# A change to a kernel

A Trainium2 kernel in Tile. Each change is traced through the code before it is run; then its result is given, and at the end why.

## The inputs

From the reference program:

~~~python
D_MODEL = 1024
BATCH = 1
SEQ = 256
DEPTH = 1
HEAD_DIM = 64
DIL_GROUPS = ((128, 1), (512, 4), (2048, 16))
A_HEADS_PER_GROUP = 4
A_HEADS = A_HEADS_PER_GROUP * len(DIL_GROUPS)
A_OUT = A_HEADS_PER_GROUP * HEAD_DIM
B_HEADS = 4
B_V_DIM = 2 * HEAD_DIM
B_OUT = B_HEADS * B_V_DIM
C_HEADS = 4
C_OUT = C_HEADS * HEAD_DIM
IDX_HEADS = 8
IDX_DIM = 64
TOPK_MAX = 256
D_FF = 2816
NUM_BUCKETS = 32
MAX_DISTANCE = 2048
BIAS_HEADS = A_HEADS + B_HEADS + C_HEADS
Q_BLOCK = 128
RMS_EPS = 1e-6
A_QKV_COLS = 3 * A_HEADS * HEAD_DIM
B_QK_COLS = 4 * B_HEADS * HEAD_DIM
B_V_COLS = B_HEADS * B_V_DIM
C_COLS = C_HEADS * HEAD_DIM + 2 * HEAD_DIM
IDX_COLS = IDX_HEADS * IDX_DIM + IDX_DIM + IDX_HEADS
GATE_COLS = 3 * D_MODEL
N_IN = A_QKV_COLS + B_QK_COLS + B_V_COLS + C_COLS + IDX_COLS + GATE_COLS
DEPTH_2 = 2
MEM_LEN = 256
MLA_HEADS = 8
MLA_NOPE = 64
MLA_ROPE = 32
MLA_V = 64
MLA_Q_RANK = 384
MLA_KV_RANK = 256
ROPE_BASE = 10000.0
NSA_HEADS = 8
NSA_KV_HEADS = 2
NSA_DH = 64
def setup_inputs(seed=0):
    out = dict(first_inputs(seed))
    for name, value in second_inputs(seed + 1).items():
        if name != "x":
            out[name + "_2"] = value
    return out
def setup_inputs(seed=0):
    import zlib
    import numpy as np
    out = dict(_drawn_inputs(seed))
    spreads = {}
    factors = {'diff_lambda': 6.145,
     'ffn2_norm': 3.001,
     'ln_in_g_2': 2.715,
     'ln_mem_g_2': 8.0,
     'ln_mem_b_2': 5.563,
     'mla_cq_g_2': 8.0,
     'mla_ckv_g_2': 8.0,
     'nsa_pe_k_2': 8.0,
     'nsa_w1_k_2': 3.304,
     'nsa_b1_k_2': 8.0,
     'nsa_w2_k_2': 3.446,
     'nsa_pe_v_2': 8.0,
     'nsa_b1_v_2': 8.0,
     'ffn_conv_b_2': 6.474}
    for name, (base, spread) in spreads.items():
        noise = np.random.default_rng([zlib.crc32(name.encode()), seed]).standard_normal(out[name].shape)
        drawn = base * np.exp(spread * noise) if base else spread * noise
        out[name] = __import__('jax').numpy.asarray(drawn.astype(out[name].dtype))
    for name, factor in factors.items():
        out[name] = (out[name] * factor).astype(out[name].dtype)
    return out
~~~

## The kernel

This version passes the check below. Parts that the changes do not touch are left out, as marked.

~~~python
import math
from contextlib import ExitStack
import numpy as np
import concourse.bacc as bacc
import concourse.bass as bass
import concourse.tile as tile
from concourse import bass_utils, mybir
F32 = mybir.dt.float32
F32R = mybir.dt.float32r
BF16 = mybir.dt.bfloat16
AF = mybir.ActivationFunctionType
ALU = mybir.AluOpType
AX = mybir.AxisListType.X
S = 256
D = 1024
DFF = 2816
NEG = -float(2.0 ** 100)
SENT = -3.0e38
ALPHA = 4.0 ** 0.25
DIL = ((128, 1), (512, 4), (2048, 16))
P = 128
NRAW, NSPLIT, NPT, CV = 2, 4, 4, 512
def cols(*rs):
    return np.concatenate([np.arange(a, b) for a, b in rs])
def weight_plan():
# ... lines 26 to 34 left out
    c0 = bv + 512
# ... lines 36 to 48 left out
    for l in range(2):
        L = str(l)
# ... lines 51 to 62 left out
    return plan
def pack_weight(inp, entry):
    src, layer, groups, kc = entry
    if isinstance(src, tuple):
# ... lines 67 to 84 left out
VEC = ["ffn1_norm", "mix_norm", "ffn2_norm", "ln_in_g_2", "ln_in_b_2", "ln_mem_g_2", "ln_mem_b_2"]
VEC_L = ["ln1_g_2", "ln1_b_2", "ln2_g_2", "ln2_b_2", "ln3_g_2", "ln3_b_2"]
def rel_bucket(dist):
    n = np.maximum(dist, 0)
    nf = np.maximum(n, 1).astype(np.float32)
    large = 16 + (np.log(nf / np.float32(16)) / np.float32(math.log(128)) * np.float32(16)).astype(np.int32)
    return np.where(n < 16, n, np.minimum(large, 31))
# ... lines 92 to 132 left out
def pack(inp):
    arrays, where = {}, {}
    arrays["x"] = inp["x"].reshape(2, P, D)
    arrays["mem"] = inp["mem_2"].reshape(2, P, D)
    for name, entry in weight_plan().items():
        arrays["w_" + name], where[name] = pack_weight(inp, entry)
    rows = [inp[v].reshape(D) for v in VEC]
    for l in range(2):
        rows += [inp[v][l] for v in VEC_L]
    arrays["vec"] = np.stack(rows)
    arrays["rel_bias"] = inp["rel_bias"]
    arrays["dlam"] = inp["diff_lambda"].reshape(1, 256)
    qk = inp["qk_gain"].reshape(6, 64).T
    arrays["qkg"] = np.concatenate([np.concatenate([qk, qk], axis=0), inp["diff_out_norm"].reshape(P, 1)], axis=1)
    lps = []
    for l in range(2):
        parts = [inp["mla_cq_g_2"][l].reshape(3, P).T, inp["mla_ckv_g_2"][l].reshape(2, P).T,
                 inp["nsa_b1_k_2"][l].reshape(P, 1), inp["nsa_b1_v_2"][l].reshape(P, 1)]
        for s in "kv":
            pe = inp["nsa_pe_" + s + "_2"][l].T
            parts.append(np.concatenate([pe, pe], axis=0))
        w2 = inp["nsa_w2_k_2"][l]
        parts += [w2, w2, inp["nsa_w2_v_2"][l]]
        cw = np.concatenate([inp["ffn_conv_w_2"][l], inp["ffn_conv_b_2"][l][None]], axis=0)
        parts.append(cw.reshape(4, 44, P).transpose(2, 0, 1).reshape(P, 176))
        lps.append(np.concatenate(parts, axis=1))
# ... lines 159 to 167 left out
class Kern:
    def __init__(self, tc, ctx, a, where):
        self.tc, self.nc, self.a, self.where = tc, tc.nc, a, where
        nc = self.nc
        pool = lambda n, b=1, **k: ctx.enter_context(tc.tile_pool(name=n, bufs=b, **k))
        self.cst = pool("cst")
        self.wp = pool("wp")
        self.act = pool("act")
        self.tmp = pool("tmp", 2)
        self.sm = pool("sm", 8)
        self.ps = pool("ps", 2, space=bass.MemoryType.PSUM)
        self.X = [self.act.tile([P, D], F32, name=f"X{t}") for t in range(2)]
        self.xT = [self.act.tile([P, 8, S], F32R, name="xT" + x) for x in "hl"]
        nc.sync.dma_start(self.X[0], a["x"][0])
        self.ident = self.const("ident", [P, P], F32)
        self.mhalf = self.cst.tile([P, 16], F32, name="mhalf")
        nc.vector.memset(self.mhalf, -0.5)
        self.deferred = []
        self.jobs = []
    def gain_first(self, wk):
        nc, v = self.nc, self.a["vec"]
        row = wk.tile([1, D], F32, name="row", bufs=1)
        nc.sync.dma_start(row, bass.AP(tensor=v.tensor, offset=v.offset, ap=[[0, 1], [1, D]]))
        ones = wk.tile([1, P], F32, name="ones", bufs=1)
        nc.vector.memset(ones, 1.0)
        g = [self.acc() for n in range(2)]
        for n in range(2):
            nc.tensor.matmul(g[n], ones, row[:, n * 512:n * 512 + 512], start=True, stop=True)
        return g
    def const(self, name, shape, dt, pool=None):
        t = (pool or self.cst).tile(shape, dt, name="c_" + name)
        self.nc.sync.dma_start(t, self.a["c_" + name])
        return t
    def acc(self, shape=(P, 512)):
        return self.ps.tile(list(shape), F32, name="acc", tag="acc", bufs=4)
    def mm(self, shape=(P, 512)):
        return self.ps.tile(list(shape), F32, name="mm", tag="mm", bufs=2)
    def tp(self, shape=(P, 512)):
        return self.ps.tile(list(shape), F32, name="tp", tag="tp", bufs=2)
    def small(self, n, name="sm"):
        return self.sm.tile([P, n], F32, name=name, tag=f"sm{n}")
    def later(self, f):
        if f is not None:
            self.deferred.append(f)
    def flush(self):
        fs, self.deferred = self.deferred, []
        for f in fs:
            f()
    def fill(self, n=1):
        for _ in range(n):
            if self.jobs:
                self.jobs.pop(0)()
# ... lines 220 to 222 left out
        live = []
        def stage(g):
            nonlocal done, used
            ok = next(g, None) is not None
            done += 1
            while used < len(fills) and used * total < done * len(fills):
                fills[used]()
                used += 1
            return ok
# ... lines 232 to 240 left out
    def piece(self, name, i, pool=None):
        nc = self.nc
        off, n, width = self.where[name][i]
        src = self.a["w_" + name]
        raw = self.wp.tile([P, 2048], F32, name="wraw", tag="wraw", bufs=NRAW)
        hi, lo = [(pool or self.wp).tile([P, 2048], F32R, name="w" + x, tag="w" + x, bufs=2 if pool else NSPLIT)
                  for x in ("hi", "lo")]
        cut = n // 2 if name == "ffn1_gu" and i < 2 else n
        for j in range(0, n, cut):
            nc.sync.dma_start(raw[:, j:j + cut],
                              bass.AP(tensor=src.tensor, offset=src.offset + off + j, ap=[[n, P], [1, cut]]))
        for j in range(0, n, CV):
            e = min(n, j + CV)
            self.split(hi[:, j:e], lo[:, j:e], raw[:, j:e])
        v = lambda z: z[:, :n].rearrange("p (c n) -> p c n", n=width)
        return v(hi), v(lo)
    def product(self, out, pairs, first=True, last=True):
        n = len(pairs)
        for i, (x, y) in enumerate(((0, 0), (0, 1), (1, 0))):
            for j, (L, R) in enumerate(pairs):
                self.nc.tensor.matmul(out, L[x], R[y], start=first and i == j == 0, stop=last and i == 2 and j == n - 1)
    def split(self, hi, lo, src):
        self.nc.scalar.activation(hi, src, AF.Copy)
        self.nc.vector.tensor_tensor(lo, src, hi, op=ALU.subtract)
    def gain(self, i):
        g = self.act.tile([P, D], F32, name="gain", tag="gain", bufs=2)
        v = self.a["vec"]
        self.nc.sync.dma_start(g, bass.AP(tensor=v.tensor, offset=v.offset + i * D, ap=[[0, P], [1, D]]))
        return g
    def power(self, src, scale, eps):
        n = src.shape[-1]
        v = self.small(n, "pv")
        self.nc.vector.tensor_scalar(v, src, scale, eps, op0=ALU.mult, op1=ALU.add)
        r = self.small(n, "pr")
        self.nc.gpsimd.tensor_tensor(r, v, self.mhalf[:, :n], op=ALU.pow)
        return r
    def rms_x(self, t, g):
        nc = self.nc
        xn = self.tmp.tile([P, D], F32, name="xn", tag="xn")
        ss = self.small(1, "ss")
        nc.scalar.activation(xn, self.X[t], AF.Square, accum_out=ss)
        r = self.power(ss, 1.0 / D, 1e-6)
        for j in range(2):
            sl = slice(j * 512, j * 512 + 512)
            nc.vector.scalar_tensor_tensor(xn[:, sl], self.X[t][:, sl], r, g[j], op0=ALU.mult, op1=ALU.mult)
        return xn
    def layer_norm(self, x, g, b):
        nc = self.nc
        st = self.sm.tile([P, 2, 6], F32, name="st", tag="st")
        for j in range(2):
            nc.vector.bn_stats(st[:, j], x[:, j * 512:j * 512 + 512])
        mv = self.small(2, "mv")
        nc.vector.bn_aggr(mv, st)
        r = self.power(mv[:, 1:2], 1.0, 1e-5)
        for j in range(2):
            sl = slice(j * 512, j * 512 + 512)
            nc.vector.scalar_tensor_tensor(x[:, sl], x[:, sl], mv[:, 0:1], g[:, sl], op0=ALU.subtract, op1=ALU.mult)
            nc.vector.scalar_tensor_tensor(x[:, sl], x[:, sl], r, b[:, sl], op0=ALU.mult, op1=ALU.add)
        return x
    def transpose(self, src, n):
        p = self.tp((P, n, P))
        for c in range(n):
            self.nc.tensor.transpose(p[:, c], src[:, c * P:(c + 1) * P], self.ident)
        return p
    def to_xT(self, t, src, dst=None):
        hi, lo = self.half(dst or self.xT, t)
        for j in range(2):
            p = self.transpose(src[:, j * 512:j * 512 + 512], 4)
            self.split(hi[:, j * 4:j * 4 + 4], lo[:, j * 4:j * 4 + 4], p)
    def half(self, xT, t):
        return [z[:, :, t * P:t * P + P] for z in xT]
    def hand_over(self, srcs, fills=1, both=False):
        self.to_xT(0, srcs[0])
        self.fill(fills)
        if both:
            self.to_xT(1, srcs[1])
        else:
            self.later(lambda: self.to_xT(1, srcs[1]))
    def units(self, name, xT, evac, groups=None, kp=2, outer="g"):
        info = self.where[name]
        ws = {}
        def unit(g, t):
            for gg in ([g] if outer == "g" else range(len(info) // kp)):
                if gg not in ws:
                    ws[gg] = [self.piece(name, gg * kp + k) for k in range(kp)]
            w = ws[g]
            width = info[g * kp][2]
            kc = info[g * kp][1] // width
            ps = self.mm()
            for k in range(kp):
                self.product(ps[:, :width], [([z[:, k * kc + c, t * P:t * P + P] for z in xT], [z[:, c] for z in w[k]])
                                             for c in range(kc)], k == 0, k == kp - 1)
            self.flush()
            self.later(evac(g, t, ps[:, :width]))
        gs = range(len(info) // kp) if groups is None else groups
        order = [(g, t) for g in gs for t in range(2)] if outer == "g" else [(g, t) for t in range(2) for g in gs]
        return [lambda g=g, t=t: unit(g, t) for g, t in order]
    def unitsT(self, name, xT, evac, groups=None):
        def unit(g):
            w = self.piece(name, g)
            ps = self.mm((P, 2, S))
            for f in range(2):
                self.product(ps[:, f], [([z[:, k, f * P:f * P + P] for z in w], [z[:, k] for z in xT]) for k in range(8)])
            self.flush()
            self.later(evac(g, ps))
        return [lambda g=g: unit(g) for g in (range(len(self.where[name])) if groups is None else groups)]
    def run(self, us):
        for u in us:
            u()
    def down_units(self, name, hT, accs, wk):
        pieces = {}
        def run(t, *chunks):
            for i in chunks:
                if i not in pieces:
                    pieces[i] = self.piece(name, i, wk)
            for i, n in [(i, n) for i in chunks for n in range(2)]:
                w = pieces[i]
                self.product(accs[t][n], [(hT(t, i, c), [z[:, c, n * 512:n * 512 + 512] for z in w]) for c in range(2)],
                             i == 0, i == 10)
        return run
    def swiglu(self, f, wk, norm, extra={}):
        nc = self.nc
        accs = [[self.acc() for n in range(2)] for t in range(2)]
        H, W = {}, {}
        def up(t, i):
            if i not in W:
                W[i] = [self.piece(f + "_gu", i * 2 + k) for k in range(2)]
            w = W[i]
            ps = self.mm()
            for k in range(2):
                self.product(ps, [([z[:, 4 * k + c, t * P:t * P + P] for z in self.xT], [z[:, c] for z in w[k]])
                                  for c in range(4)], k == 0, k == 1)
            self.flush()
            th = wk.tile([P, 256], F32, name="th", tag="th")
            nc.scalar.activation(th, ps[:, :256], AF.Tanh, scale=0.5)
            h1 = wk.tile([P, 256], F32, name="h1", tag="h1")
            nc.vector.scalar_tensor_tensor(h1, th, 1.0, ps[:, :256], op0=ALU.add, op1=ALU.mult)
            h2 = wk.tile([P, 256], F32, name="h2", tag="h2")
            nc.vector.tensor_tensor(h2, h1, ps[:, 256:], op=ALU.mult)
            def turn():
                p = self.transpose(h2, 2)
                hh, hl = H[t, i] = [wk.tile([P, 2, P], F32R, name="h" + x, tag=f"h{x}{t}", bufs=3) for x in "hl"]
                self.split(hh, hl, p)
            self.later(turn)
        dn = self.down_units(f + "_dn", lambda t, i, c: [z[:, c] for z in H[t, i]], accs, wk)
        def resid(t):
            for n in range(2):
                sl = slice(n * 512, n * 512 + 512)
                nc.vector.scalar_tensor_tensor(self.X[t][:, sl], accs[t][n], 0.25, self.X[t][:, sl],
                                               op0=ALU.mult, op1=ALU.add)
            return norm(t)
        for i in range(11):
            up(0, i)
            up(1, i)
            if i in extra:
                extra[i]()
            if i:
                dn(0, i - 1)
                if i < 10:
                    dn(1, i - 1)
        self.flush()
        dn(0, 10)
        r0 = resid(0)
        dn(1, 9, 10)
        return r0, resid(1)
    def softmax_rows(self, ps, n, p, sums):
        nc = self.nc
        nm = self.small(4, "nm")
        nc.vector.tensor_reduce(nm[:, :n], ps, axis=AX, op=ALU.max, negate=True)
        for h in range(n):
            nc.scalar.activation(p[:, h], ps[:, h], AF.Exp, bias=nm[:, h:h + 1], accum_out=sums[:, h:h + 1])
    def p_transposed(self, p, n, wk, on_act=False):
        nc = self.nc
        pt = wk.tile([P, 4, P], F32, name="pt", tag="pt", bufs=NPT)
        t = self.transpose(p, n)
        if on_act:
            nc.scalar.activation(pt[:, :n], t, AF.Copy)
        else:
            nc.vector.tensor_copy(pt[:, :n], t)
        return pt
    def qk_norm(self, ps, nh, wk):
        nc = self.nc
        q = wk.tile([P, 512], F32, name="qn", tag="w2k", bufs=4)
        w = q[:, :nh * 64].rearrange("p (h e) -> p h e", e=64)
        nc.scalar.activation(q[:, :nh * 64], ps, AF.Square)
        ss = self.small(8, "ss8")
        nc.vector.tensor_reduce(ss[:, :nh], w, axis=AX, op=ALU.add)
        r = self.power(ss[:, :nh], 1.0 / 64, 1e-6)
        nc.vector.tensor_tensor(w, ps.rearrange("p (h e) -> p h e", e=64), r[:, :, None].to_broadcast([P, nh, 64]),
                                op=ALU.mult)
        return q
    def bias_tables(self, wk):
        nc = self.nc
        rb = wk.tile([32, 20], F32, name="rb")
        nc.sync.dma_start(rb, self.a["rel_bias"])
        big = wk.tile([P, 8, 384], F32, name="big", tag="late")
        oh = big[:32, :4]
        nc.sync.dma_start(oh, self.a["c_onehot"])
        self.udram = self.tc.dram_tile([20, 384], F32, name="udram")
        for i, (lo, hi) in enumerate(((0, 4), (4, 8), (8, 12), (12, 20))):
            p = self.tp()
            nc.tensor.matmul(p[:hi - lo, :384], rb[:, lo:hi], oh[:, i], start=True, stop=True)
            u, n = big[:8, 4 + i % 2], big[:8, 6 + i % 2]
            nc.sync.dma_start(n[:hi - lo], self.a["c_uneg"][lo:hi])
            nc.vector.tensor_tensor(u[:hi - lo], p[:hi - lo, :384], n[:hi - lo], op=ALU.add)
            nc.sync.dma_start(self.udram[lo:hi], u[:hi - lo])
    def bias_load(self, wk, sets):
        nc = self.nc
        u = self.udram
        hi = wk.tile([P, 6, S], F32R, name="bhi", tag="bhi")
        lo = wk.tile([P, 6, S], F32R, name="blo", tag="blo")
        at = 0
        for first, step, n in sets:
            raw = self.tmp.tile([P, 4, S], F32, name="hraw", tag="xn")
# ... lines 455 to 459 left out
    def bias_mm(self, ps, b):
        nc = self.nc
        nc.tensor.matmul(ps, self.flip, b[0], start=True, stop=False)
        nc.tensor.matmul(ps, self.flip, b[1], start=False, stop=False)
    def mixer_setup(self, wk):
        nc, a = self.nc, self.a
        flip = self.const("flip", [P, P], F32, wk)
        self.flip = wk.tile([P, P], F32R, name="flipr")
        nc.vector.tensor_copy(self.flip, flip)
        self.causal = self.const("causal", [P, S], F32, wk)
        qkg = self.qkg = wk.tile([P, 7], F32, name="qkg")
# ... lines 471 to 473 left out
        dl = wk.tile([P, 512], F32, name="dl", tag="w2k", bufs=4)
# ... lines 475 to 479 left out
        de = wk.tile([P, 2], F32, name="de")
        nc.vector.tensor_reduce(de, dp, axis=AX, op=ALU.add)
        nc.scalar.activation(de, de, AF.Exp)
        nlam = self.nlam = wk.tile([P, 1], F32, name="nlam")
        nc.vector.tensor_tensor(nlam, de[:, 1:2], de[:, 0:1], op=ALU.subtract)
        nc.vector.tensor_scalar(nlam, nlam, -(0.8 - 0.6 * math.exp(0.0)), None, op0=ALU.add)
        self.bias_tables(wk)
    def mixer(self, wk, norm):
        nc, a = self.nc, self.a
        xT, qkg = self.xT, None
        cb = wk.tile([P, 8, S], F32, name="cb", tag="cb")
        widx = wk.tile([P, 2, 8], F32, name="widx")
        va = wk.tile([P, 2, 768], F32, name="va")
        vb = wk.tile([P, 2, 512], F32, name="vb")
        vc = wk.tile([P, 2, 64], F32, name="vc")
        oa = wk.tile([P, 2, 256], F32, name="oa")
        oc = wk.tile([P, 2, 256], F32, name="oc")
        th = wk.tile([P, 2, 2 * D], F32, name="th")
        selb = [wk.tile([P, S], BF16, name=f"selb{t}") for t in range(2)]
        def scaled(dst, src, c):
            nc.scalar.activation(dst, src, AF.Identity, scale=self.qkg[:, c:c + 1])
        def ev_idx(g_, t, ps):
            q = wk.tile([P, 512], F32, name="qi", tag="w2k", bufs=4)
            nc.scalar.activation(q, ps, AF.Copy)
            def turn():
                p = self.transpose(q, 4)
                nc.vector.tensor_copy(cb[:, 0:4, t * P:t * P + P], p)
            return turn
        def ev_c(g_, t, ps):
            q = self.qk_norm(ps[:, :320], 5, wk)
            dup = wk.tile([P, 4, 64], F32, name="dup", tag="dup")
# ... lines 511 to 514 left out
            def turn():
                p = self.tp((P, 4, P))
                for c in range(2):
                    nc.tensor.transpose(p[:, c], q[:, c * P:c * P + P], self.ident)
                    nc.tensor.transpose(p[:, 2 + c], dup[:, 2 * c:2 * c + 2], self.ident)
                sl = slice(t * P, t * P + P)
                scaled(cb[:, 5:7, sl], p[:, 0:2], 4)
                scaled(cb[:, 7, sl], p[:, 2], 5)
                nc.vector.tensor_copy(cb[:, 4, sl], p[:, 3])
            return turn
        def ev_aqk(g_, t, ps):
            q = self.qk_norm(ps, 8, wk)
            def turn():
                p = self.transpose(q, 4)
                sl = slice(t * P, t * P + P)
                nq = min(max(6 - 4 * g_, 0), 4)
                if nq:
                    scaled(qka[:, g_ * 4:g_ * 4 + nq, sl], p[:, :nq], 0)
                if nq < 4:
                    nc.vector.tensor_scalar(qka[:, g_ * 4 + nq:g_ * 4 + 4, sl], p[:, nq:], self.qkg[:, 1:2], None,
                                            op0=ALU.mult)
            return turn
        def ev_v(g_, t, ps):
            dst = (va[:, t, :512], va[:, t, 512:], vb[:, t])[g_]
            nc.scalar.activation(dst, ps, AF.Copy)
        def nk(t):
            return (256, 0) if t else (128, 128)
        def index(t):
            n, c0 = nk(t)
            nh = 512 // n
            w = wk.tile([P, S], F32, name="sc", tag="sc", bufs=2)[:, :n]
            for k0 in range(0, 4, nh):
# ... lines 547 to 552 left out
                for i in range(2):
                    r = wk.tile([P, 512], F32, name="rl", tag="w2k", bufs=4).rearrange("p (c k) -> p c k", k=n)
# ... lines 555 to 565 left out
        def attend_c(t, bias):
# ... lines 567 to 577 left out
            for i in range(2):
                p = wk.tile([P, 512], F32, name="pc", tag="w2k", bufs=4)
# ... lines 580 to 595 left out
        def attend_a(s0, t, bias):
# ... lines 597 to 610 left out
            for i in range(2):
                pr = self.tmp.tile([P, D], F32, name="pa", tag="xn")
# ... lines 613 to 644 left out
        qka = wk.tile([P, 12, S], F32, name="qka", tag="late")
# ... lines 646 to 652 left out
        bt = wk.tile([P, 8, S], F32, name="bt", tag="cb")
        def ev_bqk(g_, t, ps):
            q = self.qk_norm(ps, 8, wk)
            def turn():
                p = self.transpose(q, 4)
                scaled(bt[:, g_ * 4:g_ * 4 + 4, t * P:t * P + P], p, 2 + g_)
            return turn
        late = {}
        def ev_gate(g_, t, ps):
            i, n = divmod(g_, 2)
            dst = late["y"][:, t, n * 512:n * 512 + 512] if i == 2 else th[:, t, i * D + n * 512:i * D + n * 512 + 512]
            nc.scalar.activation(dst, ps, AF.Tanh, scale=0.5)
# ... lines 665 to 670 left out
        l = wk.tile([P, 3 * D], F32, name="late", tag="late")
        ob = l[:, :D].rearrange("p (t c) -> p t c", t=2)
        y = late["y"] = l[:, D:].rearrange("p (t c) -> p t c", t=2)
        def attend_b(h0, t, bias):
# ... lines 675 to 686 left out
            for i in range(2):
                p = wk.tile([P, 512], F32, name="pb", tag="w2k", bufs=4)
# ... lines 689 to 707 left out
        def turn_ac(t):
            hi, lo = self.half(xT, t)
            p = self.tp((P, 4, P))
            for c in range(2):
                nc.tensor.transpose(p[:, c], oa[:, t, c * P:c * P + P], self.ident)
                nc.tensor.transpose(p[:, 2 + c], oc[:, t, c * P:c * P + P], self.ident)
            self.split(hi[:, 0:4], lo[:, 0:4], p)
# ... lines 715 to 728 left out
        def turn_b(t):
            hi, lo = self.half(xT, t)
            sq = wk.tile([P, 512], F32, name="sq", tag="w2k", bufs=4)
# ... lines 732 to 737 left out
            def turn():
                p = self.transpose(ob[:, t], 4)
                g = self.qkg[:, 6:7]
                nc.scalar.activation(hi[:, 4:8], p, AF.Identity, scale=g)
                nc.vector.scalar_tensor_tensor(lo[:, 4:8], p, g, hi[:, 4:8], op0=ALU.mult, op1=ALU.subtract)
# ... lines 743 to 746 left out
        def branch_b(n, t):
            if n not in wb:
                wb[n] = self.piece("br_b", n)
            yy = y[:, t, n * 512:n * 512 + 512]
            ps = self.mm()
            self.product(ps, [([z[:, 4 + c, t * P:t * P + P] for z in xT], [z[:, c] for z in wb[n]]) for c in range(4)])
            self.flush()
            b = th[:, t, D + n * 512:D + n * 512 + 512]
            nc.vector.scalar_tensor_tensor(b, b, 1.0, ps, op0=ALU.add, op1=ALU.mult)
            nc.vector.tensor_tensor(yy, yy, b, op=ALU.add)
        for t in range(2):
            turn_ac(t)
        fills = [lambda n=n, t=t: branch_ac(n, t) for n in range(2) for t in range(2)]
        first = turn_b(0)
        fills.insert(1, first)
        self.weave([attend_b(0, 1, bias), attend_b(2, 1, bias)], fills)
        second = turn_b(1)
        branch_b(0, 0)
        branch_b(1, 0)
        second()
        res = []
        def ev(n, t, ps):
            xs = self.X[t][:, n * 512:n * 512 + 512]
            nc.vector.scalar_tensor_tensor(xs, ps, 0.5, xs, op0=ALU.mult, op1=ALU.add)
            if n == 1:
                res.append(norm(t))
        us = self.units("w_out", xT, ev)
        branch_b(0, 1)
        self.to_xT(0, y[:, 0])
        branch_b(1, 1)
        us[0]()
        self.to_xT(1, y[:, 1])
        self.run(us[1:])
        return res
    def out_norm(self, name, add, norm):
        res = []
        def ev(n, t, ps):
            add(t, n, ps, self.X[t][:, n * 512:n * 512 + 512])
            if n == 1:
                res.append(norm(t))
        self.run(self.units(name, self.xT, ev))
        return res
    def layer_params(self, l, wk):
        nc = self.nc
        lp = wk.tile([P, 263], F32, name="lp")
        nc.sync.dma_start(lp, self.a["lpar"][l][:, :263])
        self.cqg, self.ckvg, self.b1 = lp[:, 0:3], lp[:, 3:5], lp[:, 5:7]
        self.pe = lp[:, 7:71].rearrange("p (s h i) -> p s h i", s=2, h=2)
        self.w2k, self.w2v = lp[:, 71:199], lp[:, 199:263]
    def memory_units(self, l, memT, wk):
        nc = self.nc
        kv = self.kv[l] = self.tc.dram_tile([P, 8, 512], F32, name=f"kv{l}")
        def keep(i, ps):
            s = wk.tile([P, 512], F32, name="kvs", tag="kvs", bufs=2)
            nc.scalar.activation(s, ps, AF.Copy)
            nc.sync.dma_start(kv[:, i], s)
        us = self.unitsT(f"xk{l}", memT, lambda g, ps: keep(g, ps.rearrange("p f s -> p (f s)")))
        return us + self.units(f"xv{l}", memT, lambda g, t, ps: keep(4 + 2 * t + g, ps))
    def nsa_mla(self, l, wk, fills):
        nc, a = self.nc, self.a
        xT = self.xT
# ... lines 808 to 810 left out
        nqT = wk.tile([P, 4, S], F32, name="nqT")
        skT = [wk.tile([P, S], F32, name=f"skT{i}") for i in range(2)]
        sv = [wk.tile([P, 2, P], F32, name=f"sv{i}") for i in range(2)]
        cT = wk.tile([P, 2, 5, S], F32R, name="cT", tag="ct")
        cT = [cT[:, x] for x in range(2)]
        kr = wk.tile([P, 2, 32], F32, name="kr")
        gate = wk.tile([P, 2, 24], F32, name="gate")
        kc2 = wk.tile([P, 2, 2, 15, 16], F32, name="kc2", tag="kc")
        om = [self.tmp.tile([P, D], F32, name="om", tag="xn") for t in range(2)]
        def rotate(dst, src, t, nh):
            C = rope[:, t, None, 0:32].to_broadcast([P, nh, 32])
            m = wk.tile([P, 4, 32], F32, name="rot", tag="rot", bufs=2)[:, :nh]
            w = wk.tile([P, 4, 32], F32, name="rot2", tag="rot2", bufs=2)[:, :nh]
            nc.vector.tensor_tensor(w, src, C, op=ALU.mult)
            for i in range(2):
                sn = rope[:, t, None, 32 + i * 16:48 + i * 16].to_broadcast([P, nh, 16])
                nc.vector.tensor_tensor(m[:, :, i * 16:i * 16 + 16], src[:, :, 16 - i * 16:32 - i * 16], sn, op=ALU.mult)
            nc.vector.tensor_tensor(dst, w, m, op=ALU.add)
        def latent(t, ps, n, g, c0):
            q = wk.tile([P, 512], F32, name="lat", tag="w2k", bufs=4)
# ... lines 831 to 834 left out
            def turn():
                p = self.transpose(q, n)
                for c in range(n):
                    hi, lo = [z[:, c0 + c, t * P:t * P + P] for z in cT]
                    nc.scalar.activation(hi, p[:, c], AF.Identity, scale=g[:, c:c + 1])
                    nc.vector.scalar_tensor_tensor(lo, p[:, c], g[:, c:c + 1], hi, op0=ALU.mult, op1=ALU.subtract)
            return turn
        def ev_tok(g, t, ps):
            if g == 0:
                nc.scalar.activation(sv[0][:, t], ps[:, 384:512], AF.Copy)
                return latent(t, ps[:, :384], 3, self.cqg, 0)
            turn = latent(t, ps[:, :256], 2, self.ckvg, 3)
            nc.scalar.activation(sv[1][:, t], ps[:, 288:416], AF.Copy)
            nc.scalar.activation(gate[:, t], ps[:, 416:440], AF.Tanh, scale=0.5)
            rotate(kr[:, t:t + 1], ps[:, None, 256:288], t, 1)
            nc.vector.tensor_scalar(gate[:, t], gate[:, t], 0.5, 0.5, op0=ALU.mult, op1=ALU.add)
            return turn
# ... lines 852 to 866 left out
        def ev_uq(g, t, ps):
            if t == 0:
                qT[g] = wk.tile([96, 4, S], F32, name="qT", tag="qT")
            q = wk.tile([P, 4, 96], F32, name="q96", tag="q96", bufs=3)
# ... lines 871 to 873 left out
            def turn():
                p = self.tp((96, 4, P))
                for h in range(4):
                    nc.tensor.transpose(p[:, h], q[:, h], self.ident)
                nc.scalar.activation(qT[g][:, :, t * P:t * P + P], p, AF.Copy, scale=96 ** -0.5)
            return turn
        wkv = []
        def ukv(g, t):
# ... lines 882 to 884 left out
            if t == 0:
                kT[g] = wk.tile([96, 4, S], F32, name="kT", tag="kT")
                vm[g] = wk.tile([P, 2, 4, 64], F32, name="vm", tag="vm")
# ... lines 888 to 891 left out
            k = wk.tile([P, 4, 96], F32, name="k96", tag="q96", bufs=3)
# ... lines 893 to 896 left out
            def turn():
                p = self.tp((96, 4, P))
                for h in range(4):
                    nc.tensor.transpose(p[:, h], k[:, h], self.ident)
                nc.vector.tensor_copy(kT[g][:, :, t * P:t * P + P], p)
            self.later(turn)
        def pv(o, pt, nh, n, v):
            for h in range(nh):
                for k in range(n // P):
                    nc.tensor.matmul(o[:, h], pt[:, h * (n // P) + k], v(k, h), start=k == 0, stop=k == n // P - 1)
        def attend_mla(g, t, h0):
# ... lines 908 to 913 left out
            p = wk.tile([P, 512], F32, name="pm", tag="w2k", bufs=4)
# ... lines 915 to 926 left out
        def weigh(t, o, f, r0, nh, first):
            dst = om[t][:, 512:].rearrange("p (g r e) -> p g r e", g=2, e=64)[:, :, r0:r0 + nh]
            fb = f[:, :, :, None].to_broadcast([P, 2, nh, 64])
            if first:
                nc.vector.tensor_tensor(dst, o, fb, op=ALU.mult)
            else:
                m = wk.tile([P, 512], F32, name="wo", tag="w2k", bufs=4)
                m = m[:, :nh * P].rearrange("p (g r e) -> p g r e", g=2, e=64)
                nc.vector.tensor_tensor(m, o, fb, op=ALU.mult)
                nc.gpsimd.tensor_tensor(dst, dst, m, op=ALU.add)
        def gates(t, b, r0, nh):
            return gate[:, t].rearrange("p (g r b) -> p b g r", g=2, b=3)[:, b, :, r0:r0 + nh]
        def attend_nsa(t, r0, b):
# ... lines 940 to 953 left out
            for i in range(2):
                p = wk.tile([P, 512], F32, name="pm", tag="w2k", bufs=4)
# ... lines 956 to 968 left out
        def compress():
            hid = wk.tile([P, 2, 2, 16], F32, name="hid")
            tmp = wk.tile([P, 2, 2, 16], F32, name="hidt")
            raw = wk.tile([32, 2, P], F32, name="hraw")
            nc.vector.memset(hid, 0.0)
            for s in range(2):
                w1 = self.wp.tile([P, 2048], F32, name="w1", tag="wraw", bufs=NRAW)
# ... lines 976 to 994 left out
            kcmp = wk.tile([P, 2, 16], F32, name="kcmp")
            nc.vector.tensor_copy(kcmp, ps)
            rep = wk.tile([P, 2, 4, 16], F32, name="rep")
# ... lines 998 to 1001 left out
            vbd = wk.tile([P, 8, 64], F32, name="vbd", tag="kc")
# ... lines 1003 to 1005 left out
        def attend_cmp(t):
# ... lines 1007 to 1015 left out
            p = wk.tile([P, 8, 16], F32, name="pcm", tag="pcm", bufs=2)
# ... lines 1017 to 1041 left out
        half = len(fills) // 2
# ... lines 1043 to 1051 left out
    def memory_attend(self, l, wk, fills):
        nc, xT = self.nc, self.xT
        kv = wk.tile([P, 8, 512], F32, name="kv")
# ... lines 1055 to 1057 left out
        qT = wk.tile([P, 8, S], F32, name="xqT")
        us = self.unitsT(f"xq{l}", xT, lambda g, ps: nc.scalar.activation(qT[:, 2 * g:2 * g + 2], ps, AF.Copy,
                                                                          scale=0.0625) and None)
        def attend(h0, t):
# ... lines 1062 to 1066 left out
            p = wk.tile([P, 2, S], F32, name="px", tag="w2k", bufs=4)
# ... lines 1068 to 1086 left out
    def conv_ffn(self, l, cw, wk, norm):
        nc, xT = self.nc, self.xT
        accs = [[self.acc() for n in range(2)] for t in range(2)]
        H = {}
        def ev(j, ps):
            us = [wk.tile([P, S], F32, name=n, tag=n) for n in ("ug", "ua")]
            for f, u in ((1, us[0]), (0, us[1])):
                c = 22 * f + j
                nc.scalar.activation(u, ps[:, f], AF.Identity, scale=cw[:, 2, c:c + 1], bias=cw[:, 3, c:c + 1])
            for f, u in ((1, us[0]), (0, us[1])):
                c = 22 * f + j
                for d in (1, 2):
                    nc.vector.scalar_tensor_tensor(u[:, d:], ps[:, f, :S - d], cw[:, 2 - d, c:c + 1], u[:, d:],
                                                   op0=ALU.mult, op1=ALU.add)
            ug, ua = us
            th = wk.tile([P, S], F32, name="th", tag="th")
            nc.scalar.activation(th, ug, AF.Tanh, scale=0.5)
            nc.vector.scalar_tensor_tensor(ug, th, 1.0, ug, op0=ALU.add, op1=ALU.mult)
            nc.gpsimd.tensor_tensor(ua, ua, ug, op=ALU.mult)
            hh, hl = H[j] = [wk.tile([P, S], F32R, name="h" + x, tag="h" + x, bufs=6) for x in "hl"]
            nc.scalar.activation(hh, ua, AF.Copy)
            nc.gpsimd.tensor_tensor(hl, ua, hh, op=ALU.subtract)
        dn = self.down_units(f"dn{l}", lambda t, i, c: [z[:, t * P:t * P + P] for z in H[2 * i + c]], accs, wk)
        def resid(t):
            for n in range(2):
                xs = self.X[t][:, n * 512:n * 512 + 512]
                nc.vector.scalar_tensor_tensor(xs, xs, ALPHA, accs[t][n], op0=ALU.mult, op1=ALU.add)
            return norm(t)
        turned = [self.tp((P, 2, S)) for j in range(2)]
        def ev_x(g_, t, ps):
            u = wk.tile([P, 512], F32, name="ux", tag="ux")
            nc.scalar.activation(u, ps, AF.Copy)
            def turn():
                for j in range(2):
                    for f in range(2):
                        c = (2 * f + j) * P
                        nc.tensor.transpose(turned[j][:, f, t * P:t * P + P], u[:, c:c + P], self.ident)
                    if t == 1:
                        ev(j, turned[j])
            return turn
        up = self.unitsT(f"up{l}", xT, lambda g, ps: ev(g + 2, ps))
        self.run(self.units(f"ux{l}", xT, ev_x))
        for i in range(1, 11):
            up[2 * i - 2]()
            up[2 * i - 1]()
            if i > 1:
                dn(0, i - 2)
                dn(1, i - 2)
        dn(0, 9, 10)
        r0 = resid(0)
        dn(1, 9, 10)
        return r0, resid(1)
def deep(nc):
    return lambda t, n, ps, xs: nc.vector.scalar_tensor_tensor(xs, xs, ALPHA, ps, op0=ALU.mult, op1=ALU.add)
def program(tc, a, where, out, upto=99):
    nc = tc.nc
    with ExitStack() as ctx:
        K = Kern(tc, ctx, a, where)
        def rms(i):
            g = K.gain(i).rearrange("p (n w) -> n p w", n=2)
            return lambda t: K.rms_x(t, g)
        def ln(i):
            g, b = K.gain(i), K.gain(i + 1)
            return lambda t: K.layer_norm(K.X[t], g, b)
        def stop(n):
            if upto == n:
                K.flush()
                for t in range(2):
                    nc.sync.dma_start(out[t], K.X[t])
            return upto <= n
        with tc.tile_pool(name="f1", bufs=2) as wk:
            g = K.gain_first(wk)
            nc.sync.dma_start(K.X[1], a["x"][1])
            K.hand_over([K.rms_x(t, g) for t in range(2)])
            K.hand_over(K.swiglu("ffn1", wk, rms(1)))
        K.identb = K.const("identb", [P, P], BF16)
        if stop(1):
            return
        with tc.tile_pool(name="mx", bufs=1) as wk:
            K.hand_over(K.mixer(wk, rms(2)))
        if stop(2):
            return
        b2 = ctx.enter_context(tc.tile_pool(name="b2", bufs=1))
        K.rope = K.const("rope", [P, 2, 64], F32, b2)
        K.misc = K.const("misc", [P, 10], F32, b2)
        K.alibi = K.const("alibi", [P, 8, S], BF16, b2)
        K.alicmp = K.const("alicmp", [P, 2, 8, 16], BF16, b2)
        K.maskb = K.const("maskb", [P, S], BF16, b2)
        K.kv = {}
        memT = [b2.tile([P, 8, S], F32R, name="mT" + x) for x in "hl"]
        with tc.tile_pool(name="f2", bufs=2) as wk:
            g, b = K.gain(5), K.gain(6)
            extra = {}
            for t in range(2):
                m = K.tmp.tile([P, D], F32, name="mem", tag="xn")
                nc.sync.dma_start(m, a["mem"][t])
                extra[2 * t + 1] = lambda m=m: K.layer_norm(m, g, b)
                extra[2 * t + 2] = lambda t=t, m=m: K.to_xT(t, m, memT)
            mem = [K.memory_units(l, memT, b2) for l in range(2)]
            K.jobs = mem[0]
            if upto == 3:
                K.swiglu("ffn2", wk, lambda t: None, extra)
                stop(3)
                return
            K.hand_over(K.swiglu("ffn2", wk, ln(3), extra))
        if stop(4):
            return
        for l in range(2):
            with tc.tile_pool(name=f"nm{l}", bufs=1) as w:
                keep = 0 if l == 0 else 1
                fills = K.jobs[:len(K.jobs) - keep]
                K.jobs = K.jobs[len(fills):] or mem[1]
                om = K.nsa_mla(l, w, fills)
                K.to_xT(0, om[0])
                K.later(lambda: K.to_xT(1, om[1]))
                K.hand_over(K.out_norm(f"out{l}", deep(nc), ln(7 + 6 * l)), both=True)
            if stop(5 + 3 * l):
                return
            with tc.tile_pool(name=f"xa{l}", bufs=1) as w:
                K.memory_attend(l, w, [])
                K.hand_over(K.out_norm(f"xo{l}", deep(nc), ln(9 + 6 * l)))
            if stop(6 + 3 * l):
                return
            with tc.tile_pool(name=f"ff{l}", bufs=2) as w:
                cw = w.tile([P, 4, 44], F32, name="cw", bufs=1)
                nc.sync.dma_start(cw, a["lpar"][l][:, 263:439])
                nc.vector.tensor_scalar(cw[:, :, :22], cw[:, :, :22], 0.5, None, op0=ALU.mult)
                if l == 0:
                    K.hand_over(K.conv_ffn(l, cw, w, ln(11)))
                else:
                    norm = ln(17)
                    def last(t):
                        norm(t)
                        nc.sync.dma_start(out[t], K.X[t])
                    K.conv_ffn(l, cw, w, last)
            if l == 0 and stop(7):
                return
def build(arrays, where, upto=99):
    nc = bacc.Bacc("TRN2", target_bir_lowering=False, num_devices=1)
    a = {k: nc.dram_tensor(k, v.shape, mybir.dt.from_np(v.dtype), kind="ExternalInput").ap() for k, v in arrays.items()}
    out = nc.dram_tensor("out", (2, P, D), F32, kind="ExternalOutput").ap()
    with tile.TileContext(nc) as tc:
        program(tc, a, where, out, upto)
    return nc
def kernel(**inputs):
    inp = {k: np.asarray(v) for k, v in inputs.items()}
    arrays, where = pack(inp)
    nc = build(arrays, where)
    res = bass_utils.run_bass_kernel_spmd(nc, [arrays], core_ids=[0])
    return res.results[0]["out"].reshape(1, S, D)
~~~

## The check

Each version is built for the chip and then run in the instruction-level simulator with its race detector on. The run must end, and the outputs must be finite and agree with the reference within bounds. A version can fail by a data race, a semaphore race, a deadlock, NaN or inf, wrong values, a read of memory that it has not written, or a refusal by the build. The simulator fills memory that was never written with NaN and refuses most reads of bytes that still belong to an earlier tile. Tile gives a tile its slot at its first write; tiles of one tag take their slots in the order in which the code first writes them, while other ready work may be reordered; a deadlock over slots is found when the kernel is built.

## Change 1, to the kernel above

~~~diff
--- before.py
+++ after.py
@@ -140,6 +140,7 @@
     for l in range(2):
         rows += [inp[v][l] for v in VEC_L]
     arrays["vec"] = np.stack(rows)
+    arrays["gcol"] = np.concatenate([inp[v].reshape(8, P).T for v in ("ffn1_norm", "ffn2_norm")], axis=1)
     arrays["rel_bias"] = inp["rel_bias"]
     arrays["dlam"] = inp["diff_lambda"].reshape(1, 256)
     qk = inp["qk_gain"].reshape(6, 64).T
@@ -179,24 +180,16 @@
         self.X = [self.act.tile([P, D], F32, name=f"X{t}") for t in range(2)]
         self.xT = [self.act.tile([P, 8, S], F32R, name="xT" + x) for x in "hl"]
         nc.sync.dma_start(self.X[0], a["x"][0])
-        self.ident = self.const("ident", [P, P], F32)
+        self.ident = self.const("ident", [P, P], F32, queue=nc.scalar)
+        self.gcol = self.cst.tile([P, 16], F32, name="gcol")
+        nc.scalar.dma_start(self.gcol, a["gcol"])
         self.mhalf = self.cst.tile([P, 16], F32, name="mhalf")
         nc.vector.memset(self.mhalf, -0.5)
         self.deferred = []
         self.jobs = []
-    def gain_first(self, wk):
-        nc, v = self.nc, self.a["vec"]
-        row = wk.tile([1, D], F32, name="row", bufs=1)
-        nc.sync.dma_start(row, bass.AP(tensor=v.tensor, offset=v.offset, ap=[[0, 1], [1, D]]))
-        ones = wk.tile([1, P], F32, name="ones", bufs=1)
-        nc.vector.memset(ones, 1.0)
-        g = [self.acc() for n in range(2)]
-        for n in range(2):
-            nc.tensor.matmul(g[n], ones, row[:, n * 512:n * 512 + 512], start=True, stop=True)
-        return g
-    def const(self, name, shape, dt, pool=None):
+    def const(self, name, shape, dt, pool=None, queue=None):
         t = (pool or self.cst).tile(shape, dt, name="c_" + name)
-        self.nc.sync.dma_start(t, self.a["c_" + name])
+        (queue or self.nc.sync).dma_start(t, self.a["c_" + name])
         return t
     def acc(self, shape=(P, 512)):
         return self.ps.tile(list(shape), F32, name="acc", tag="acc", bufs=4)
@@ -284,7 +277,7 @@
             sl = slice(j * 512, j * 512 + 512)
             nc.vector.scalar_tensor_tensor(xn[:, sl], self.X[t][:, sl], r, g[j], op0=ALU.mult, op1=ALU.mult)
         return xn
-    def layer_norm(self, x, g, b):
+    def layer_norm(self, x, g, b, store=None):
         nc = self.nc
         st = self.sm.tile([P, 2, 6], F32, name="st", tag="st")
         for j in range(2):
@@ -296,6 +289,8 @@
             sl = slice(j * 512, j * 512 + 512)
             nc.vector.scalar_tensor_tensor(x[:, sl], x[:, sl], mv[:, 0:1], g[:, sl], op0=ALU.subtract, op1=ALU.mult)
             nc.vector.scalar_tensor_tensor(x[:, sl], x[:, sl], r, b[:, sl], op0=ALU.mult, op1=ALU.add)
+            if store is not None:
+                (nc.scalar if j else nc.sync).dma_start(store[:, sl], x[:, sl])
         return x
     def transpose(self, src, n):
         p = self.tp((P, n, P))
@@ -307,6 +302,26 @@
         for j in range(2):
             p = self.transpose(src[:, j * 512:j * 512 + 512], 4)
             self.split(hi[:, j * 4:j * 4 + 4], lo[:, j * 4:j * 4 + 4], p)
+    def x_to_xT(self, t, c0):
+        nc = self.nc
+        hi, lo = self.half(self.xT, t)
+        for j in range(2):
+            p = self.transpose(self.X[t][:, j * 512:j * 512 + 512], 4)
+            for c in range(4):
+                k = 4 * j + c
+                g = self.gcol[:, c0 + k:c0 + k + 1]
+                nc.scalar.activation(hi[:, k], p[:, c], AF.Identity, scale=g)
+                nc.vector.scalar_tensor_tensor(lo[:, k], p[:, c], g, hi[:, k], op0=ALU.mult, op1=ALU.subtract)
+    def row_scales(self, t):
+        nc = self.nc
+        sq = self.tmp.tile([P, D], F32, name="sq", tag="xn")
+        ss = self.small(1, "ss")
+        nc.scalar.activation(sq, self.X[t], AF.Square, accum_out=ss)
+        r = self.power(ss, 1.0 / D, 1e-6)
+        rs = self.sm.tile([P, 2], F32, name="rs", tag="rs", bufs=2)
+        nc.vector.tensor_scalar(rs[:, 0:1], r, 0.5, None, op0=ALU.mult)
+        nc.vector.tensor_tensor(rs[:, 1:2], r, r, op=ALU.mult)
+        return rs
     def half(self, xT, t):
         return [z[:, :, t * P:t * P + P] for z in xT]
     def hand_over(self, srcs, fills=1, both=False):
@@ -349,17 +364,18 @@
             u()
     def down_units(self, name, hT, accs, wk):
         pieces = {}
-        def run(t, *chunks):
+        def run(t, *chunks, ns=(0, 1)):
             for i in chunks:
                 if i not in pieces:
                     pieces[i] = self.piece(name, i, wk)
-            for i, n in [(i, n) for i in chunks for n in range(2)]:
+            for i, n in [(i, n) for i in chunks for n in ns]:
                 w = pieces[i]
                 self.product(accs[t][n], [(hT(t, i, c), [z[:, c, n * 512:n * 512 + 512] for z in w]) for c in range(2)],
                              i == 0, i == 10)
         return run
-    def swiglu(self, f, wk, norm, extra={}):
-        nc = self.nc
+    def swiglu(self, f, wk, norm, c0, extra={}):
+        nc = self.nc
+        rs = {}
         accs = [[self.acc() for n in range(2)] for t in range(2)]
         H, W = {}, {}
         def up(t, i):
@@ -368,15 +384,34 @@
             w = W[i]
             ps = self.mm()
             for k in range(2):
-                self.product(ps, [([z[:, 4 * k + c, t * P:t * P + P] for z in self.xT], [z[:, c] for z in w[k]])
-                                  for c in range(4)], k == 0, k == 1)
+                part(ps, w, t, k)
             self.flush()
+            gate(t, i, ps)
+        def part(ps, w, t, k):
+            self.product(ps, [([z[:, 4 * k + c, t * P:t * P + P] for z in self.xT], [z[:, c] for z in w[k]])
+                              for c in range(4)], k == 0, k == 1)
+        def first():
+            W[0] = w = [None, None]
+            pss = [self.mm() for t in range(2)]
+            self.x_to_xT(0, c0)
+            for k in range(2):
+                w[k] = self.piece(f + "_gu", k)
+                for t in range(2):
+                    if k == 0 and t == 1:
+                        self.x_to_xT(1, c0)
+                    part(pss[t], w, t, k)
+                if k == 0:
+                    for t in range(2):
+                        rs[t] = self.row_scales(t)
+            for t in range(2):
+                gate(t, 0, pss[t])
+        def gate(t, i, ps):
             th = wk.tile([P, 256], F32, name="th", tag="th")
-            nc.scalar.activation(th, ps[:, :256], AF.Tanh, scale=0.5)
+            nc.scalar.activation(th, ps[:, :256], AF.Tanh, scale=rs[t][:, 0:1])
             h1 = wk.tile([P, 256], F32, name="h1", tag="h1")
             nc.vector.scalar_tensor_tensor(h1, th, 1.0, ps[:, :256], op0=ALU.add, op1=ALU.mult)
             h2 = wk.tile([P, 256], F32, name="h2", tag="h2")
-            nc.vector.tensor_tensor(h2, h1, ps[:, 256:], op=ALU.mult)
+            nc.vector.scalar_tensor_tensor(h2, h1, rs[t][:, 1:2], ps[:, 256:], op0=ALU.mult, op1=ALU.mult)
             def turn():
                 p = self.transpose(h2, 2)
                 hh, hl = H[t, i] = [wk.tile([P, 2, P], F32R, name="h" + x, tag=f"h{x}{t}", bufs=3) for x in "hl"]
@@ -390,8 +425,11 @@
                                                op0=ALU.mult, op1=ALU.add)
             return norm(t)
         for i in range(11):
-            up(0, i)
-            up(1, i)
+            if i:
+                up(0, i)
+                up(1, i)
+            else:
+                first()
             if i in extra:
                 extra[i]()
             if i:
@@ -484,7 +522,7 @@
         nc.vector.tensor_tensor(nlam, de[:, 1:2], de[:, 0:1], op=ALU.subtract)
         nc.vector.tensor_scalar(nlam, nlam, -(0.8 - 0.6 * math.exp(0.0)), None, op0=ALU.add)
         self.bias_tables(wk)
-    def mixer(self, wk, norm):
+    def mixer(self, wk):
         nc, a = self.nc, self.a
         xT, qkg = self.xT, None
         cb = wk.tile([P, 8, S], F32, name="cb", tag="cb")
@@ -764,12 +802,9 @@
         branch_b(0, 0)
         branch_b(1, 0)
         second()
-        res = []
         def ev(n, t, ps):
             xs = self.X[t][:, n * 512:n * 512 + 512]
             nc.vector.scalar_tensor_tensor(xs, ps, 0.5, xs, op0=ALU.mult, op1=ALU.add)
-            if n == 1:
-                res.append(norm(t))
         us = self.units("w_out", xT, ev)
         branch_b(0, 1)
         self.to_xT(0, y[:, 0])
@@ -777,7 +812,6 @@
         us[0]()
         self.to_xT(1, y[:, 1])
         self.run(us[1:])
-        return res
     def out_norm(self, name, add, norm):
         res = []
         def ev(n, t, ps):
@@ -1134,7 +1168,8 @@
                 dn(1, i - 2)
         dn(0, 9, 10)
         r0 = resid(0)
-        dn(1, 9, 10)
+        for n in range(2):
+            dn(1, 9, 10, ns=(n,))
         return r0, resid(1)
 def deep(nc):
     return lambda t, n, ps, xs: nc.vector.scalar_tensor_tensor(xs, xs, ALPHA, ps, op0=ALU.mult, op1=ALU.add)
@@ -1155,15 +1190,16 @@
                     nc.sync.dma_start(out[t], K.X[t])
             return upto <= n
         with tc.tile_pool(name="f1", bufs=2) as wk:
-            g = K.gain_first(wk)
             nc.sync.dma_start(K.X[1], a["x"][1])
-            K.hand_over([K.rms_x(t, g) for t in range(2)])
-            K.hand_over(K.swiglu("ffn1", wk, rms(1)))
-        K.identb = K.const("identb", [P, P], BF16)
+            norm = []
+            def late():
+                norm.append(rms(1))
+                K.identb = K.const("identb", [P, P], BF16)
+            K.hand_over(K.swiglu("ffn1", wk, lambda t: norm[0](t), 0, {5: late}))
         if stop(1):
             return
         with tc.tile_pool(name="mx", bufs=1) as wk:
-            K.hand_over(K.mixer(wk, rms(2)))
+            K.mixer(wk)
         if stop(2):
             return
         b2 = ctx.enter_context(tc.tile_pool(name="b2", bufs=1))
@@ -1185,10 +1221,10 @@
             mem = [K.memory_units(l, memT, b2) for l in range(2)]
             K.jobs = mem[0]
             if upto == 3:
-                K.swiglu("ffn2", wk, lambda t: None, extra)
+                K.swiglu("ffn2", wk, lambda t: None, 8, extra)
                 stop(3)
                 return
-            K.hand_over(K.swiglu("ffn2", wk, ln(3), extra))
+            K.hand_over(K.swiglu("ffn2", wk, ln(3), 8, extra))
         if stop(4):
             return
         for l in range(2):
@@ -1214,10 +1250,9 @@
                 if l == 0:
                     K.hand_over(K.conv_ffn(l, cw, w, ln(11)))
                 else:
-                    norm = ln(17)
+                    gl, bl = K.gain(17), K.gain(18)
                     def last(t):
-                        norm(t)
-                        nc.sync.dma_start(out[t], K.X[t])
+                        K.layer_norm(K.X[t], gl, bl, store=out[t])
                     K.conv_ffn(l, cw, w, last)
             if l == 0 and stop(7):
                 return
~~~

### Trace

1. Hunks in order.
- `pack`: new DRAM array `gcol`, [128,16], columns 0-7 from `ffn1_norm`, 8-15 from `ffn2_norm`.
- `Kern.__init__`: `ident` loads on `nc.scalar`; new `self.gcol` in pool `cst`; `gain_first` and its two `acc` tiles go; `const` gains `queue`.
- `layer_norm`: optional `store`, one DMA per 512-column half.
- New `x_to_xT` (tag `tp`, writes `xT`) and `row_scales` (tag `xn` in `tmp`, tag `sm1`, new tag `rs` with 2 slots).
- `down_units`: keyword `ns`.
- `swiglu`: `c0`, `part`, `first`, `gate`; two `mm` tiles open at once; gate scales from `rs[t]`.
- `mixer`: no norm and no result list.
- `conv_ffn`: last down projection runs per n.
- `program`: `late` at i=5, callers pass 0 or 8, final norm stores halves.

2. `gcol` layout. `inp[v].reshape(8, P).T` puts gain[128k+p] at row p, column k. `x_to_xT` uses `self.gcol[:, c0 + k:c0 + k + 1]` with k = 4j+c, so k runs 0..7 and columns run 0..7 or 8..15. Chunk k of the transposed X holds features 128k+p on partition p. The indices match. The writer is `nc.scalar.dma_start(self.gcol, a["gcol"])`, issued before any reader. The end of `pack` is left out, so the array's final handling is not visible.

3. Operands of `x_to_xT`. `activation(hi[:, k], p[:, c], AF.Identity, scale=g)` reads PSUM with an SBUF [P,1] scale. The following `scalar_tensor_tensor` has one PSUM tensor, one SBUF tensor and a [P,1] scalar. The Trainium skill (PSUM page) permits at most one PSUM tensor input on VectorE, so this is legal. `lo = p*g - hi` is the right residual.

4. Does the algebra hold? With ps the product of x*gain and the weights, gate = r*psg and up = r*psu. `scale=rs[t][:, 0:1]` is 0.5r, giving tanh(gate/2). h1 = (th+1)*psg and h2 = h1*r²*psu, which equals the old (th+1)*gate*up. `resid` keeps 0.25. `rs[:, 1:2]` is r*r. The values agree.

5. PSUM in `first`. `acc` has 4 slots, `mm` 2 and `tp` 2, eight banks. `pss[0]` is first written by `part(pss[0], w, 0, 0)`, then `pss[1]`. Each is its own bank, so k=0 on one does not clear bits of the other. `x_to_xT(1, c0)` comes before `part(pss[1], w, 1, 0)`. Start is at k=0, stop at k=1. Sound.

6. Is work left over in `deferred` when `first` starts, since `first` has no flush? For ffn1 the list is empty. For ffn2, the last `w_out` unit does `self.flush()` and then `self.later(evac(...))` with `ev` returning None, which `later` ignores. It is empty. Then `gate(0,0)` and `gate(1,0)` queue two turns, run by the flush in `up(0,1)`; `h2` has 2 slots in pools with bufs=2 and the next h2 comes after that flush.

7. Slots of tag `xn` in `tmp`: the pool is `pool("tmp", 2)` and no use overrides it, so there are 2 slots. For ffn1, `row_scales(0)` and `row_scales(1)` write `sq` with nothing earlier held. Each `sq` has only its activation as accessor, so both release at once, and the two `rms_x` tiles at the end follow. Nothing blocks here.

8. Tag `xn` for ffn2. Before the call, `program` runs
`m = K.tmp.tile([P, D], F32, name="mem", tag="xn")` and `nc.sync.dma_start(m, a["mem"][t])` for t=0 and t=1. Both slots now belong to m0 and m1. Accessors of m0: its DMA, `K.layer_norm(m, g, b)` in `extra[1]`, and the transposes of `K.to_xT(t, m, memT)` in `extra[2]`. For m1: `extra[3]` and `extra[4]`.
Inside `swiglu`, `first()` runs at i=0 and calls `row_scales(0)`, which writes `sq` in tag `xn`. It is written after both mem tiles in that tag, so it needs one of their slots, and m0's, the first to come free, is released only after `extra[2]`.

9. Could the scheduler run `extra[1]` and `extra[2]` ahead of `sq`, since other ready work may be reordered? Trace what they need.
- `extra[2]` calls `transpose`, first writing a `tp` tile. Tiles of one tag are first written in code order. Earlier `tp` tiles include those of `turn` for (0,0) and (1,0), run by the flush in `up(0,1)`.
- That `turn` transposes `h2`, which reads `rs[0][:, 1:2]`.
- `rs[0]` comes from `r`, from `ss`, from `nc.scalar.activation(sq, self.X[t], AF.Square, accum_out=ss)`.
- That activation waits for m0's slot.
So sq → release of m0 → `tp` of extra[2] → `tp` of turn(0,0) → h2 → rs[0] → sq. It is a closed cycle.

10. A second cycle, independent of `tp`: `layer_norm(m0)` calls `power`, whose `pv` and `pr` are in tag `sm1`. `ss` of `row_scales(0)` is also `sm1` and earlier in code order, and it is written by the same blocked activation. `pv` cannot be first written before `ss`. So `extra[1]` cannot finish either.

11. Did the removed code avoid this? Formerly the ffn2 norms were `rms_x` in the mixer's `ev`, whose `xn` tiles were written before the mem tiles and consumed by `hand_over`. Inside ffn2, no `xn` tile was written between the mem DMAs and `extra[4]`. The new `sq` is the only one.

12. Remaining places. `rs` slots: two live tiles, and ffn2's pair takes over once ffn1's gates are done. `gain`: `rms(1)` at i=5 precedes gains 5, 6, 3, 4, with readers that end in order. `conv_ffn`: pieces 9 and 10 are cached in `pieces` with 2 slots and H[18..21] fit in 6, so two passes by n reuse them; each bank still starts at i==0 and stops at i==10. The final stores read X halves after their last write. `weave` and parts of the mixer are left out and bear on none of this.

13. Weighing. The full build reaches ffn2 with `upto=99`, so the cycle of step 9 is met on every schedule while slots are assigned. No earlier refusal or race was found. The forecast is a deadlock over the `xn` slots, reported when the kernel is built.

Verdict before the run: it deadlocks (chance of passing: 3 in 100).

### Result

The version deadlocked.

~~~text
DeadlockException: Deadlock detected!
Tile gain_4320 (needed by I-4321, InstDMACopy from kernel.py::261) is waiting for a slot of tag 'gain' (without tag= or offset=, a tile's tag is its name) of pool 'act' (bufs=2); all of that tag's slots are held by gain_4310, gain_4318.
Tile sq_4416 (needed by I-4418, InstActivation from kernel.py::319) is waiting for a slot of tag 'xn' of pool 'tmp' (bufs=2); all of that tag's slots are held by mem_4312, mem_4314.
Tile mm_4508 (needed by I-4509, InstMatmult from kernel.py::254) is waiting for a slot of tag 'mm' (without tag= or offset=, a tile's tag is its name) of pool 'ps' (bufs=2); all of that tag's slots are held by mm_4326, mm_4327.
Tile whi_4791 (needed by I-4794, InstActivation from kernel.py::256) is waiting for a slot of tag 'whi' (without tag= or offset=, a tile's tag is its name) of pool 'wp' (bufs=4); all of that tag's slots are held by whi_4485, whi_4497, whi_4641, whi_4653.
Tile wraw_4903 (needed by I-4906, InstDMACopy from kernel.py::243) is waiting for a slot of tag 'wraw' (without tag= or offset=, a tile's tag is its name) of pool 'wp' (bufs=2); all of that tag's slots are held by wraw_4790, wraw_4802.
If the tiles on a line above must be live at the same time, raise bufs= for their tag or give some of them another tag.
  line 1269, in kernel: nc = build(arrays, where)
  line 1263, in build: with tile.TileContext(nc) as tc:
~~~

## Trying a fix

Steps 8 to 10 found this fault. `sq_4416` waits on tag `xn` of pool `tmp`, whose two slots `mem_4312` and `mem_4314` hold; the other four lines stall behind it. The repair must first write the mem tiles after both `sq` tiles, without a third slot.

~~~diff
--- before.py
+++ after.py
@@ -1214,9 +1214,12 @@
             g, b = K.gain(5), K.gain(6)
             extra = {}
+            mems = {}
+            def load_mem(t):
+                m = mems[t] = K.tmp.tile([P, D], F32, name="mem", tag="xn")
+                nc.sync.dma_start(m, a["mem"][t])
+                K.layer_norm(m, g, b)
             for t in range(2):
-                m = K.tmp.tile([P, D], F32, name="mem", tag="xn")
-                nc.sync.dma_start(m, a["mem"][t])
-                extra[2 * t + 1] = lambda m=m: K.layer_norm(m, g, b)
-                extra[2 * t + 2] = lambda t=t, m=m: K.to_xT(t, m, memT)
+                extra[2 * t + 1] = lambda t=t: load_mem(t)
+                extra[2 * t + 2] = lambda t=t: K.to_xT(t, mems[t], memT)
             mem = [K.memory_units(l, memT, b2) for l in range(2)]
             K.jobs = mem[0]
~~~

At i=0 the two `sq` tiles take the `xn` slots and each leaves after its activation; the mem tiles follow at i=1 and i=3. The gains of `ln(3)` still wait for the two memory norms, which now need only X, `sq` and small tiles, so no cycle returns. No tile is added. The remaining risk is a fault that the deadlock hid, such as a numerical bound, in parts that no run has reached. Chance of passing: 88 in 100.

The patched version passed the check.

The pass confirms that no slot cycle is left and that no second fault was hidden; the patched version was not run on a chip. The patch cures the fault for the check and keeps all of change 1. It gives up loading both mem tiles before `swiglu`. "The repair must" was too strict: the message also names a larger `bufs=` or another tag. The forecast's "need only X, `sq` and small tiles" is too narrow: the memory norms also read gains 5 and 6 and the loaded `mem` data. No other printed place needs mending.

## Why change 1 failed

The deciding rule is the check's own: a tile gets its slot at its first write, and tiles of one tag are first written in code order. A write whose slot is freed only by work that needs its own result can therefore never be placed. Before the change, the norm's `xn` tiles for ffn2 were written in the mixer, ahead of the mem tiles, so `swiglu` asked for no `xn` slot while those were held.

On a chip. The build stops while the instructions are being ordered, so no program exists and nothing reaches a chip.

The trace in hindsight. Steps 8 and 9 decided it, and both hold. Step 10's second cycle through `sm1` is not listed by name. It is likely supported: `gain_4310` is still held while `gain_4318` already has a slot, which fits multiplications by g that were ordered and later ones, using `r` and b, that were not. The patched version moves the first writes of the mem tiles behind both `sq` tiles, where their norms already stood. No `sq` then waits for a mem tile, so neither cycle remains. Its pass also bears out steps 5 and 12 on the `mm` banks and the `rs` slots, and answers for the left-out end of `pack`, `weave` and parts of the mixer as far as the check reaches.

To carry over. When a change adds a temporary under an existing tag, list which tiles of that tag are already written and still have a use to come at every call site. Here the first call was free and the second met two preloaded tiles whose release depended on the new temporary's result.
